# A change to a kernel

A Trainium2 kernel in Tile. Each change is traced through the code before it is run; then its result is given, and at the end why.

## The inputs

From the reference program:

~~~python
D_MODEL = 1024
BATCH = 1
SEQ = 1024
DEPTH = 1
N_SB_HEADS = 8
SB_HEAD_DIM = 64
SB_WIDTH = N_SB_HEADS * SB_HEAD_DIM
POOL_WINDOWS = (2, 4, 8, 16)
N_POOL_GROUPS = len(POOL_WINDOWS)
POOL_GROUP_DIM = 128
POOL_WIDTH = N_POOL_GROUPS * POOL_GROUP_DIM
MIX_WIDTH = SB_WIDTH + POOL_WIDTH
IN_PROJ_WIDTH = 3 * SB_WIDTH + POOL_WIDTH
Q_BLOCK = 128
N_EXPERT_GROUPS = 4
EXPERTS_PER_GROUP = 4
N_EXPERTS = N_EXPERT_GROUPS * EXPERTS_PER_GROUP
TOP_K_IN_GROUP = 2
EXPERT_HIDDEN = 512
DEEPNORM_ALPHA = (2.0 * DEPTH) ** 0.25
DEEPNORM_BETA = (8.0 * DEPTH) ** -0.25
LN_EPS = 1e-5
N_MOD = 6
kernel_name = "hybrid_stickbreak_pool_hmoe_deepnorm_adaln"
_drawn_inputs = setup_inputs
def setup_inputs(seed: int = 0) -> dict:
    key = jax.random.key(seed)
    ks = jax.random.split(key, 20)
    f32 = jnp.float32
    n = lambda k, shape, s: jax.random.normal(k, shape, f32) * s
    d = D_MODEL
    w_in = n(ks[4], (DEPTH, d, IN_PROJ_WIDTH), d ** -0.5)
    v_cols = jnp.zeros((IN_PROJ_WIDTH,), f32).at[2 * SB_WIDTH:3 * SB_WIDTH].set(1.0)
    w_in = w_in * (1.0 + (DEEPNORM_BETA - 1.0) * v_cols)
    return {
        "x": n(ks[0], (BATCH, SEQ, d), 1.0),
        "c": n(ks[1], (BATCH, d), 1.0),
        "w_ada": n(ks[2], (DEPTH, d, N_MOD * d), 0.1 * d ** -0.5),
        "b_ada": n(ks[3], (DEPTH, N_MOD * d), 0.01),
        "w_in": w_in,
        "w_pool": n(ks[5], (DEPTH, N_POOL_GROUPS, POOL_GROUP_DIM, POOL_GROUP_DIM), POOL_GROUP_DIM ** -0.5),
        "pool_scale": 1.0 + n(ks[6], (DEPTH, POOL_WIDTH), 0.05),
        "w_out": n(ks[7], (DEPTH, MIX_WIDTH, d), DEEPNORM_BETA * MIX_WIDTH ** -0.5),
        "ln1_g": 1.0 + n(ks[8], (DEPTH, d), 0.02),
        "ln1_b": n(ks[9], (DEPTH, d), 0.02),
        "w_router_group": n(ks[10], (DEPTH, d, N_EXPERT_GROUPS), d ** -0.5),
        "b_router_group": n(ks[11], (DEPTH, N_EXPERT_GROUPS), 0.01),
        "w_router_expert": n(ks[12], (DEPTH, d, N_EXPERTS), d ** -0.5),
        "b_router_expert": n(ks[13], (DEPTH, N_EXPERTS), 0.01),
        "w_gate": n(ks[14], (DEPTH, N_EXPERTS, d, EXPERT_HIDDEN), d ** -0.5),
        "w_up": n(ks[15], (DEPTH, N_EXPERTS, d, EXPERT_HIDDEN), DEEPNORM_BETA * d ** -0.5),
        "w_down": n(ks[16], (DEPTH, N_EXPERTS, EXPERT_HIDDEN, d), DEEPNORM_BETA * EXPERT_HIDDEN ** -0.5),
        "ln2_g": 1.0 + n(ks[17], (DEPTH, d), 0.02),
        "ln2_b": n(ks[18], (DEPTH, d), 0.02),
    }
def setup_inputs(seed=0):
    import zlib
    import numpy as np
    out = dict(_drawn_inputs(seed))
    spreads = {}
    factors = {'b_ada': 6.167,
     'pool_scale': 3.402,
     'ln1_g': 24.574,
     'ln1_b': 23.372,
     'b_router_group': 200.0,
     'b_router_expert': 200.0,
     'ln2_g': 23.757,
     'ln2_b': 23.998,
     'w_router_expert': 19.226,
     'w_router_group': 6.523,
     'w_gate': 5.814,
     'w_up': 5.431,
     'w_down': 5.434}
    for name, (base, spread) in spreads.items():
        noise = np.random.default_rng([zlib.crc32(name.encode()), seed]).standard_normal(out[name].shape)
        drawn = base * np.exp(spread * noise) if base else spread * noise
        out[name] = __import__('jax').numpy.asarray(drawn.astype(out[name].dtype))
    for name, factor in factors.items():
        out[name] = (out[name] * factor).astype(out[name].dtype)
    return out
~~~

## The kernel

This version passes the check below. Parts that the changes do not touch are left out, as marked.

~~~python
from contextlib import ExitStack
import numpy as np
import concourse.bass as bass
import concourse.tile as tile
from concourse import mybir
from concourse._compat import with_exitstack
F32 = mybir.dt.float32
F32R = mybir.dt.float32r
BF16 = mybir.dt.bfloat16
I32 = mybir.dt.int32
AF = mybir.ActivationFunctionType
OP = mybir.AluOpType
PSUM = bass.MemoryType.PSUM
DRAM = bass.MemoryType.DRAM
P = 128
S = 1024
D = 1024
NT = S // P
KC = D // P
HD = 64
HB = 64
QB = 32
QUARTER = tuple(slice(QB * q, QB * q + QB) for q in range(4))
PICK = (mybir.EngineType.Pool, lambda nc: nc.gpsimd)
HALF = (slice(0, HD), slice(HD, P))
TG = 2
NPAIR = 4
ALPHA = 2.0 ** 0.25
EPS = 1e-5
NE = 16
NCH = 24
GRP = 4
NG = NCH // GRP
NOTOK = 4096
NS = 2
ND = NE - NS
L2 = 1
L4 = 2
NB = 2
PY = 1
PT = 0.0
NFILL = 47
NSB = NFILL - 2
XN = "dppdpapp"
ADS = 1
XD = ()
SGD = 0
SGA = 1
WS = "vvvv"
PRE = 0
SPLIT = 800
NSP = 5
RB = 0
TB = 1
MT = 2
# ... lines 56 to 63 stand in the diff
ADA = (0, 2, 4, 6, 8, 11, 14, 17, 20)
AB = 6
WB = 3
XA0 = 4
WO = (4, 8)
WOP = (1, 3, 5, 7)
WL = (0, 0)
ULV = ()
# ... lines 72 to 79 stand in the diff
ORDERS = (UP, UP, DN, DN)
WINDOWS = (2, 4, 8, 16)
def row_bcast(ap, n, off=0):
    return bass.AP(tensor=ap.tensor, offset=ap.offset + off, ap=[[0, P], [1, n]])
@with_exitstack
def hybrid_layer(ctx: ExitStack, tc: tile.TileContext, x, c, w_ada, b_ada, w_qk, w_v, w_p, w_pool,
                 pool_scale, w_out, ln1_g, ln1_b, w_r, b_r, w_moe, ln2_g, ln2_b, eye, out):
    nc = tc.nc
    consts = ctx.enter_context(tc.tile_pool(name="consts", bufs=1))
    dram = ctx.enter_context(tc.tile_pool(name="dram", bufs=1, space=DRAM))
    pss = ExitStack()
    ps = pss.enter_context(tc.tile_pool(name="ps", bufs=2, space=PSUM))
    ybuf = dram.tile([S, D], F32, name="ybuf")
    u2d = dram.tile([S, D], F32, name="u2d")
    table = dram.tile([P * P, 2], F32, name="table")
    modrow = dram.tile([32, P], F32, name="modrow")
    nc.scalar.preload_act_table_set("sigmoid_and_others")
    diff = consts.tile([P, P], I32, name="diff")
    nc.gpsimd.iota(diff, pattern=[[1, P]], base=0, channel_multiplier=-1)
    ident = consts.tile([P, P], F32, name="ident")
    nc.sync.dma_start(ident, eye)
    tri = consts.tile([P, P], BF16, name="tri")
    nc.vector.tensor_scalar(tri, diff, 0.0, None, op0=OP.is_gt)
    maskb = consts.tile([P, P], BF16, name="maskb")
    nc.vector.tensor_scalar(maskb, tri, -1.0, 1.0e30, op0=OP.add, op1=OP.mult)
    identb = consts.tile([P, P], BF16, name="identb")
    nc.vector.tensor_scalar(identb, diff, 0.0, None, op0=OP.is_equal)
    zcol = consts.tile([P, 1], F32, name="zcol")
    nc.gpsimd.memset(zcol, 0.0)
    cnt_i = consts.tile([P, 16], I32, name="cnt_i")
# ... lines 110 to 113 left out
    sg = consts.tile([P, D], F32, name="sg")
    nhalf = consts.tile([P, 1], F32, name="nhalf")
    nc.gpsimd.memset(nhalf, -0.5)
    mod = consts.tile([P, 48], F32, name="mod")
# ... lines 118 to 121 left out
    def after(a, b, c=mybir.DependencyClass.NoSync):
        tc.add_manual_dep(b.ins, a.ins.name, mybir.DependencyInfo(c, mybir.DependencyReason.DATA), reason="order")
    def layer_norm_stats(src, st):
        bn = st.tile([P, 2, 6], F32, name="bn")
        for h in range(2):
            nc.vector.bn_stats(bn[:, h], src[:, h * 512:(h + 1) * 512])
        mv = st.tile([P, 2], F32, name="mv")
        nc.vector.bn_aggr(mv, bn.rearrange("p a b -> p (a b)"))
        rs = st.tile([P, 1], F32, name="rs")
        nc.vector.tensor_scalar(rs, mv[:, 1:2], EPS, None, op0=OP.add)
        nc.gpsimd.tensor_tensor(rs, rs, nhalf, op=OP.pow)
        return mv[:, 0:1], rs
    low, attn, ph = ExitStack(), ExitStack(), ExitStack()
    hold = ctx.enter_context(tc.tile_pool(name="hold", bufs=1))
    arena = hold.tile([P, 4, D], F32, name="arena")
    mixT = hold.tile([P, KC, S], F32, name="mixT")
    if True:
        up = ph.enter_context(tc.tile_pool(name="up", side="right", bufs=1))
        uh = up.tile([P, KC, S], F32R, name="uh")
        ul = up.tile([P, KC, S], F32R, name="ul")
        wi = ph.enter_context(tc.tile_pool(name="wi", side="right", bufs=2))
        sgl = [None]
        def load_w(src, raw=None, m="av"):
            raw_first = raw is not None
            if raw is None:
                raw = wi.tile([P, KC, P], F32, name="wraw", bufs=1)
            nc.sync.dma_start(raw, src)
            h = wi.tile([P, KC, P], F32R, name="wh")
            if m[0] == "a":
                ih = nc.scalar.activation(h, raw, AF.Copy)
                if raw_first and SGA:
                    after(sgl[0], ih)
            elif m[0] == "v":
                nc.vector.tensor_copy(h, raw)
            else:
                nc.gpsimd.tensor_copy(h, raw)
            l = wi.tile([P, KC, P], F32R, name="wl")
            (nc.vector if m[1] == "v" else nc.gpsimd).tensor_sub(l, raw, h)
            return h, l
        def evac_q(q):
            return lambda p, cs: nc.scalar.activation(q[:, cs], p, AF.Copy, scale=HD ** -0.5)
        def evac_k(k):
            return lambda p, cs: nc.scalar.activation(k[:, cs], p, AF.Copy)
        Q, K = {}, {}
        def new_q(cpair):
            qk = qk1 if cpair % 2 else qk0
            Q[cpair] = qk.tile([P, S], F32, name="q")
            return evac_q(Q[cpair])
        def new_k(cpair):
            qk = qk1 if cpair % 2 else qk0
            K[cpair] = qk.tile([P, S], F32, name="k")
            return evac_k(K[cpair])
        def ada(d, wt):
            nc.sync.dma_start(wt, w_ada[d])
            nc.vector.tensor_tensor_reduce(wt, wt, sg, 1.0, bada[:, d:d + 1], op0=OP.mult, op1=OP.add,
                                           accum_out=mod[:, d:d + 1])
        with ExitStack() as p1:
# ... lines 179 to 181 left out
            def v_mm(pv, i, k):
                ts = slice(i * P, (i + 1) * P)
# ... lines 184 to 186 left out
            def half_mm(k, n, zqk, pv):
                cs = slice(n * 512, (n + 1) * 512)
# ... lines 189 to 194 left out
            def modulate(k, n):
                cs = slice(n * 512, (n + 1) * 512)
                s1, h1 = mod[:, 8 + k:9 + k], mod[:, k:k + 1]
                nc.scalar.activation(uh[:, k, cs], xT[:, k, cs], AF.Identity, bias=h1, scale=s1)
                nc.vector.tensor_scalar(xT[:, k, cs], xT[:, k, cs], s1, h1, op0=OP.mult, op1=OP.add)
                (nc.vector if (k, n) in ULV else nc.gpsimd).tensor_sub(ul[:, k, cs], xT[:, k, cs], uh[:, k, cs])
            def accumulators():
                zqk, zv = ps.tile([P, 1024], F32, name="zz"), ps.tile([P, 1024], F32, name="zz")
                return zqk, [ps.tile([P, 512], F32, name="mm") for _ in range(2)] + [zv[:, :512], zv[:, 512:]]
            xT = mixT
            with ExitStack() as p0:
                adap = p0.enter_context(tc.tile_pool(name="adap", bufs=AB))
                st = p0.enter_context(tc.tile_pool(name="st", bufs=3))
                cc = st.tile([P, KC], F32, name="cc", bufs=1)
                nc.sync.dma_start(cc, c)
                sc = st.tile([P, KC], F32, name="sc", bufs=1)
                nc.scalar.activation(sc, cc, AF.Sigmoid)
                nc.vector.tensor_mul(sc, sc, cc)
                cb = adap.tile([P, KC, P], F32, name="wada")
                nc.vector.tensor_copy(cb, sc[:, :, None].to_broadcast([P, KC, P]))
# ... lines 215 to 219 left out
                else:
                    sgl[0] = nc.scalar.activation(sg, pz, AF.Copy)
                def x_tile(i):
                    xt = arena[:, i] if i < 4 else adap.tile([P, D], F32, name="wada")
                    nc.sync.dma_start(xt, x[i * P:(i + 1) * P])
                    mean, rs = layer_norm_stats(xt, st)
                    nb = st.tile([P, 1], F32, name="nb")
                    if XN[i] != "a":
                        nc.vector.tensor_scalar(nb, mean, -1.0, None, op0=OP.mult)
                        eng = nc.gpsimd if XN[i] == "p" else nc.vector
                        eng.tensor_scalar(xt, xt, nb, rs, op0=OP.add, op1=OP.mult)
                    else:
                        nc.vector.tensor_scalar(nb, mean, rs, -1.0, op0=OP.mult, op1=OP.mult)
                        nc.scalar.activation(xt, xt, AF.Identity, bias=nb, scale=rs)
                    for g in range(2):
                        pt = ps.tile([P, 4, P], F32, name="tr")
                        for j in range(4):
                            nc.tensor.transpose(pt[:, j], xt[:, (4 * g + j) * P:(4 * g + j + 1) * P], ident)
                        dst = xT[:, 4 * g:4 * g + 4, i * P:(i + 1) * P]
                        if (i, g) in XD:
                            nc.vector.tensor_copy(dst, pt)
                        else:
                            ev = nc.scalar.activation(dst, pt, AF.Copy)
                            if SGA:
                                after(sgl[0], ev)
# ... lines 245 to 255 left out
                for k in range(KC):
# ... lines 257 to 260 left out
                    ada(8 + k, arena[:, k % 4] if k >= 4 else adap.tile([P, D], F32, name="wada"))
                    ada(k, adap.tile([P, D], F32, name="wada"))
# ... lines 263 to 267 left out
                    nc.scalar.activation(wvh[:, k], wvr, AF.Copy)
                    nc.gpsimd.tensor_sub(wvl[:, k], wvr, wvh[:, k])
                    nc.vector.tensor_scalar(mod[:, 8 + k:9 + k], mod[:, 8 + k:9 + k], 1.0, None, op0=OP.add)
# ... lines 271 to 277 left out
            def evacuate(n, zqk, pv):
                cs = slice(n * 512, (n + 1) * 512)
                qe(zqk[:, :512], cs)
                ke(zqk[:, 512:], cs)
                for i in range(4):
                    nc.scalar.activation(V[:, :, 4 * n + i], pv[i].rearrange("p (c t) -> p c t", c=NPAIR), AF.Copy)
# ... lines 284 to 287 left out
            for k in range(KC):
                modulate(k, 1)
                half_mm(k, 1, zqk, pv)
                for d in range(16 + ADA[k], 16 + ADA[k + 1]):
                    ada(d, arena[:, d % 4])
# ... lines 293 to 296 left out
        NN = [attn.enter_context(tc.tile_pool(name="n0", bufs=1)).tile([P, 2, S], F32, name="N0")]
        pps = ExitStack()
        pp = pps.enter_context(tc.tile_pool(name="pp", bufs=1))
        NN.append(pp.tile([P, 2, S], F32, name="N1"))
        ST = {}
        behind_av = [None]
        def s1(cp, i):
            nk = S - i * P
            ts = slice(i * P, (i + 1) * P)
            cuts = (0, nk) if nk <= 512 else (0, nk // 2, nk)
            zs = []
            for c0, c1 in zip(cuts, cuts[1:]):
                z = ps.tile([P, 2, 512], F32, name="zz")[:, :, :c1 - c0]
                mid = max(P, (c1 - c0) // 2)
                for a, b in ((0, mid), (mid, c1 - c0)):
                    if a == b:
                        continue
                    for hd, r in enumerate(HALF):
                        mm = nc.tensor.matmul(z[:, hd, a:b], Q[cp][r, ts], K[cp][r, i * P + c0 + a:i * P + c0 + b],
                                              start=True, stop=c0 > 0 or a > 0)
                        if behind_av[0] is not None:
                            after(behind_av[0], mm)
# ... lines 319 to 322 left out
                zs.append((z, c0, c1))
            u = units.index((cp, i))
            ST[cp, i] = zs, arena[:, 2 * (u % 2):2 * (u % 2) + 2], NN[(u + 1) % 2 if u < 3 * NT else 0]
        def s1b(cp, i):
            nk = S - i * P
            zs, E, N = ST[cp, i]
            for z, c0, c1 in zs:
                n1 = min(c1, nk - 1)
                nc.scalar.activation(N[:, :, c0 + 1:n1 + 1], z[:, :, :n1 - c0], AF.Sigmoid, scale=-1.0)
                nc.scalar.activation(E[:, :, c0:c1], z, AF.Sigmoid)
        def s2(cp, i):
            nk = S - i * P
            zs, E, N = ST[cp, i]
            for hd in range(2):
                nc.vector.tensor_tensor_scan(N[:, hd, 1:nk], N[:, hd, 1:nk], zcol.to_broadcast([P, nk - 1]), 1.0,
                                             op0=OP.mult, op1=OP.add)
                nc.vector.tensor_mul(E[:, hd, 1:nk], E[:, hd, 1:nk], N[:, hd, 1:nk])
        def s4(cp, i):
            nb = NT - i
            E = ST.pop((cp, i))[1]
            ATs = [[], []]
            for hd in range(2):
                for g in range(0, nb, 4):
                    n = min(4, nb - g)
                    AT = ap.tile([P, 4, P], F32, name="AT", bufs=4)
                    ATs[hd].append(AT)
                    pt = ps.tile([P, 4, P], F32, name="tr")
                    for j in range(n):
                        nc.tensor.transpose(pt[:, j], E[:, hd, (g + j) * P:(g + j + 1) * P], ident)
# ... lines 352 to 453 left out
        for _ in fill:
# ... lines 455 to 458 left out
        pt = ps.tile([P, 512], F32, name="tr")
# ... lines 460 to 466 left out
    XG = [vrow[3], vrow[1], vrow[0]]
    G1R, SH2R, S2R, G2R = (row_bcast(modrow[:], D, r * D) for r in range(4))
    p3s = ExitStack()
    p3 = p3s.enter_context(tc.tile_pool(name="p3", side="right", bufs=1))
# ... lines 471 to 537 left out
        nc.vector.tensor_scalar(var, var, scale, EPS, op0=OP.mult, op1=OP.add)
        nc.gpsimd.tensor_tensor(var, var, nhalf, op=OP.pow)
    def square_sum(xt, nm):
        sq = p3.tile([P, 1], F32, name="sq", bufs=2)
        junk = p3.tile([P, D], BF16, name="junk")
        nc.scalar.activation(junk, xt, AF.Square, bias=nm, accum_out=sq)
        inv_std(sq, 1.0 / D)
        return sq
    def bn_sum(xt):
        bn = p3.tile([P, 2, 6], F32, name="bn")
        for h in range(2):
            nc.vector.bn_stats(bn[:, h], xt[:, h * 512:(h + 1) * 512])
        mv = p3.tile([P, 2], F32, name="mv", bufs=2)
# ... lines 551 to 554 left out
    def affine(xt, nm, rs, g, b, cut, order=lambda *a: None):
        v, p = slice(0, cut), slice(cut, D)
        order("d", nc.vector.scalar_tensor_tensor(xt[:, v], xt[:, v], nm, g[:, v], op0=OP.add, op1=OP.mult))
        nc.vector.scalar_tensor_tensor(xt[:, v], xt[:, v], rs, b[:, v], op0=OP.mult, op1=OP.add)
        order("p", nc.gpsimd.tensor_scalar(xt[:, p], xt[:, p], nm, rs, op0=OP.add, op1=OP.mult))
        nc.gpsimd.tensor_mul(xt[:, p], xt[:, p], g[:, p])
        nc.gpsimd.tensor_add(xt[:, p], xt[:, p], b[:, p])
# ... lines 562 to 571 left out
    def wout_mm(n):
# ... lines 573 to 582 left out
        for h in range(2):
# ... lines 584 to 592 left out
            nc.vector.scalar_tensor_tensor(xt[:, cs], xt[:, cs], ALPHA, pm, op0=OP.mult, op1=OP.add,
                                           accum_out=hs[:, h:h + 1])
            yield
        last = n == NT - 1
        if last:
            nm, rs = bn_sum(xt)
        else:
            nm = p3.tile([P, 1], F32, name="nm", bufs=2)
            nc.vector.tensor_scalar(nm, hs[:, 0:1], hs[:, 1:2], -1.0 / D, op0=OP.add, op1=OP.mult)
            rs = square_sum(xt, nm)
        affine(xt, nm, rs, g1, b1, SPLIT)
        sx = p3.tile([P, 1], F32, name="sx", bufs=2)
        nc.scalar.activation(AX, xt, AF.Copy, scale=ALPHA, accum_out=sx)
        nc.sync.dma_start(ybuf[ts], AX)
        if last:
            nm, rs = bn_sum(xt)
        else:
            nm = p3.tile([P, 1], F32, name="nm", bufs=2)
            nc.vector.tensor_scalar(nm, sx, -1.0 / (D * ALPHA), None, op0=OP.mult)
            rs = square_sum(xt, nm)
        affine(xt, nm, rs, sc2, h2, SPLIT)
        nc.sync.dma_start(u2d[ts], xt)
    turned = []
    def wout_tail(n):
# ... lines 617 to 619 left out
        for g in range(2):
            if n >= NT - 2:
                pt = ps.tile([P, KC, P], F32, name="zz")[:, :4]
            else:
                pt = ps.tile([P, 4, P], F32, name="tr")
            for j in range(4):
                nc.tensor.transpose(pt[:, j], xt[:, (4 * g + j) * P:(4 * g + j + 1) * P], ident)
            if g and n == NT - 1:
                nc.vector.tensor_copy(uT[:, 4 * g:4 * g + 4], pt)
            else:
                turned[:] = [nc.scalar.activation(uT[:, 4 * g:4 * g + 4], pt, AF.Copy)]
        pr = ps.tile([P, 512], F32, name="tr")
        for k in range(KC):
            q = slice(32 * (k % 4), 32 * (k % 4) + 32)
            nc.tensor.matmul(pr[q, :P], wr[:, k], uT[:, k], start=k < 4, stop=k >= KC - 4)
        nc.scalar.activation(rowsb, pr[:, :P], AF.Copy)
# ... lines 636 to 638 left out
        if n in batches:
            pending.append(route(*batches[n]))
            next(pending[-1])
    def route(j0, j1):
        n = j1 - j0
        last = n == 1
        js = slice(j0, j1)
        t = lambda name, *sh, dt=F32: p3.tile([P, n, *sh], dt, name=f"{name}{n}", tag=f"r_{name}")
        X = mybir.AxisListType.X
        def first_max(v, k, m, oh):
            full = [P, n, k, 4]
            nc.vector.tensor_reduce(m, v, axis=X, op=OP.max)
# ... lines 651 to 653 left out
            nc.vector.tensor_reduce(km, oh, axis=X, op=OP.max)
# ... lines 655 to 661 left out
        nc.vector.scalar_tensor_tensor(es, o1[:, :, 1:], -3.0e38, lg[:, :, 1:], op0=OP.mult, op1=OP.add)
        first_max(es, 4, m2, o2)
        for ch, o in enumerate((o1[:, :, 1:], o2)):
# ... lines 665 to 670 left out
        gx, gy, gs, ed = t("gx", 4), t("gy", 4), t("gs"), t("ed")
        nc.vector.tensor_sub(gx, lg[:, :, 0], m1[:, :, 0:1].to_broadcast([P, n, 4]))
        nc.scalar.activation(gy, gx, AF.Sigmoid, scale=-1.0)
# ... lines 674 to 676 left out
        nc.vector.tensor_reduce(gs, gx, axis=X, op=OP.add)
        nc.vector.reciprocal(gs, gs)
        nc.vector.tensor_sub(m2, m2, m1[:, :, 1:])
        nc.vector.tensor_mul(m2, m2, goh)
        nc.vector.tensor_reduce(ed, m2, axis=X, op=OP.add)
        w = pay[:, js, :, 1]
        for ch, sign in enumerate((-1.0, 1.0)):
            nc.scalar.activation(w[:, :, ch], ed, AF.Sigmoid, scale=sign)
        nc.vector.tensor_mul(w, w, gs[:, :, None].to_broadcast([P, n, 2]))
        if last:
            junk = p3.tile([P, D], BF16, name="junk").bitcast(F32)
            MP = junk[:, 3 * P:3 * P + 64].rearrange("p (c e k) -> p c e k", c=2, e=16)
            nc.vector.tensor_scalar(MP[..., 0], M[:, 0], tok[:, NT - j1:NT - j0], None, op0=OP.mult)
# ... lines 690 to 695 left out
        if last:
            yield place(pr, junk, MP, M[:, 0], j0)
            return
        R = p3.tile([P, D], BF16, name="junk").bitcast(F32)[:, :n * 16].rearrange("p (n e) -> p n e", e=16)
        v, vi, a = t("v", 2), t("vi", 2, dt=I32), t("a", 2, dt=I32)
        nc.vector.scalar_tensor_tensor(R, prv, 16.0, eidx[:, None, :].to_broadcast([P, n, 16]), op0=OP.mult, op1=OP.add)
        nc.vector.tensor_mul(M, M, R[:, :, None, :].to_broadcast([P, n, 2, 16]))
        nc.vector.tensor_reduce(v, M, axis=X, op=OP.add)
# ... lines 704 to 710 left out
        for j in range(j0, j1):
            for ch in range(2):
                st = nc.gpsimd.indirect_dma_start(
                    out=table[:], out_offset=bass.IndirectOffsetOnAxis(ap=slot[:, j, ch:ch + 1], axis=0),
                    in_=pay[:, j, ch], in_offset=None)
                for o in scatters:
                    tc.declare_no_dep(st.ins, o.ins, reason="slots are distinct")
                scatters.append(st)
# ... lines 719 to 722 left out
    def rank_experts(m):
# ... lines 724 to 726 left out
        g = p3.tile([P, D], BF16, name="junk").bitcast(F32)[0:1, :ND * ND].rearrange("p (a b) -> p a b", a=ND)
        full = [1, ND, ND]
        nc.vector.scalar_tensor_tensor(key, pc[0:1, NS:16], 16.0, eidx[0:1, NS:], op0=OP.mult, op1=OP.add)
        nc.vector.tensor_tensor(g, key[:, None, :].to_broadcast(full), key[:, :, None].to_broadcast(full), op=OP.is_gt)
        nc.vector.tensor_reduce(rank_of, g, axis=mybir.AxisListType.X, op=OP.add)
    def by_place(out, v, g):
# ... lines 733 to 736 left out
        with nc.allow_low_precision(reason="small integers"):
            nc.vector.tensor_reduce(out, g, axis=mybir.AxisListType.X, op=OP.add)
    placed = []
    def place(pr, junk, MP, M, i):
# ... lines 741 to 744 left out
        with nc.allow_low_precision(reason="ranks are small integers"):
            nc.vector.tensor_reduce(rank, M, axis=X, op=OP.add)
# ... lines 747 to 750 left out
        if not placed:
            placed.append(ps.tile([P, 512], F32, name="mm")[:, :2 * P].rearrange("p (s c) -> p s c", c=2))
        acc = placed[0]
        B = junk[:, P:3 * P].rearrange("p (b c) -> p b c", b=NT)
        hots = ((rowsb, t("hot", NT, 32)), (junk[:, :P], B))
        for ch, (A, B) in enumerate(hots):
# ... lines 757 to 765 left out
        return nc.vector.tensor_tensor(Ti[:, :, 0], acc[:, :, 0], Ti[:, :, 0], op=OP.add)
    NL, NH = 11, 3
    RAW = [arena[:, 2 * a:2 * a + 2].rearrange("p a (c n) -> p (a c) n", n=512) for a in range(2)]
    RAW += [mixT[:, 2 * a:2 * a + 2].rearrange("p a (c n) -> p (a c) n", n=512) for a in range(4)]
    def load_group(m):
        e, g = divmod(m, NG)
        gs = slice(g * GRP, (g + 1) * GRP)
        if e < NS:
            return nc.sync.dma_start(RAW[m % NL], w_moe[e, :, gs])
        r = nc.values_load(perm[0:1, e - NS:e - NS + 1], engines=[mybir.EngineType.SP], min_val=0, max_val=NE - 1)
        return nc.sync.dma_start(RAW[m % NL], w_moe[bass.ds(r, 1), :, gs].rearrange("o p c n -> (o p) c n"))
# ... lines 777 to 781 left out
    def advance_queue(n):
        while n > 0 and queue:
            if next(queue[0], queue) is queue:
# ... lines 785 to 787 left out
    def push(n):
        def gen():
            for i, _ in enumerate(wout_mm(n)):
                if i == RB and pending:
                    next(pending.pop(0))
# ... lines 793 to 798 left out
        queue.append(gen())
# ... lines 800 to 818 left out
    ring = moe.enter_context(tc.tile_pool(name="ring", bufs=1))
    RAW += [ring.tile([P, GRP, 512], F32, name=f"raw{i}") for i in range(len(RAW), NL)]
    LR = [ring.tile([P, GRP, 512], F32R, name=f"LR{i}") for i in range(NH)]
    HR = [ring.tile([P, GRP, 512], F32R, name=f"HR{i}") for i in range(NH)]
    XA = [[ring.tile([P, KC, P], F32R, name=f"xa{a}{i}") for i in range(2)] for a in range(2)]
    for m in range(6, NL):
        load_group(m)
    nc.gpsimd.memset(XG[0], 0.0)
    while pending:
        next(pending.pop(0))
    wout_tail(NT - 1)
    ready = next(pending.pop(0))
# ... lines 831 to 836 left out
    nc.vector.tensor_reduce(cntmax, pc[0:1, :16], axis=mybir.AxisListType.X, op=OP.max)
    nblk = consts.tile([1, 16], I32, name="nblk")
    nc.vector.tensor_scalar(nblk, cnt, P - 1, None, op0=OP.add)
# ... lines 840 to 842 left out
    ps = ctx.enter_context(tc.tile_pool(name="ps2", bufs=2, space=PSUM))
    act = moe.enter_context(tc.tile_pool(name="act", bufs=2))
    xb = act.tile([P, KC, HB], F32, name="xb", bufs=1)
    g2row = sg
    nc.sync.dma_start(g2row, G2R)
    gb = RAW[8].rearrange("p (r a) n -> p r (a n)", r=2)
    newest = {}
    def note(k, ins):
        newest[k] = ins
        return ins
    def split_group(s):
        m = NG * (s // NSP) + s % NSP
        r, l, h = RAW[m % NL], LR[s % NH], HR[s % NH]
        for a in range(2):
            cs = slice(2 * a, 2 * a + 2)
            rnd = note("a", nc.scalar.activation(h[:, cs], r[:, cs], AF.Copy))
            if s == 0:
                after(turned[0], rnd)
            sub = note("d", nc.vector.tensor_sub(l[:, cs], r[:, cs], h[:, cs]))
            if s < NH:
                after(ready, sub)
    TP = act.tile([P, 2, ND, 2], F32, name="TP", bufs=1)
    def slots(e, b, n):
        if e < NS:
            return Ti[:n, b * 16 + e, 0:1], T[:n, b * 16 + e, 1:2]
        return TP.bitcast(I32)[:n, b, e - NS, 0:1], TP[:n, b, e - NS, 1:2]
    def pick(e):
        r = nc.values_load(perm[0:1, e - NS:e - NS + 1], engines=[PICK[0]], min_val=0, max_val=NE - 1)
        src = Ti.rearrange("p (b e) c -> p b e c", e=16)[:, 0:2, bass.ds(r, 1)]
        PICK[1](nc).tensor_copy(TP.bitcast(I32)[:, :, e - NS:e - NS + 1], src)
    def gather(e, b, rows=P):
        return nc.gpsimd.indirect_dma_start(
            out=XG[2 if b else e % 2][:rows], out_offset=None, in_=u2d[:],
            in_offset=bass.IndirectOffsetOnAxis(ap=slots(e, b, rows)[0], axis=0),
# ... lines 877 to 887 stand in the diff
        for g in range(2):
            pt = ps.tile([P, 4, HB], F32, name="tr")
            for j in range(4):
                nc.tensor.transpose(pt[:, j], XG[2][:HB, (4 * g + j) * P:(4 * g + j + 1) * P], ident[:HB, :HB])
            note("a", nc.scalar.activation(xb[:, 4 * g:4 * g + 4], pt, AF.Copy))
    def behind(k, ins):
        if k in newest:
# ... lines 895 to 932 stand in the diff
            if i < NT:
                st.append(fin_stats(i, ys[i]))
                yield
            if i >= FL:
                fin_out(i - FL, ys[i - FL], *st[i - FL])
                yield
            if i < NT:
                st[i] = fin_rs(i, *st[i])
    sent = [[]]
# ... lines 942 to 948 stand in the diff
        if e + NS < NE:
            pick(e + NS)
        cnts = (P, HB)
        xa_h, xa_l = XA[e % 2]
        hts = []
        def raw(g, j):
            return RAW[(NG * e + g) % NL][:, j]
        def mm_split(o, xh, xl, s, j, first, end):
            tick()
            h, l = HR[s % NH][:, j], LR[s % NH][:, j]
            nc.tensor.matmul(o, xh, h, start=first, stop=False)
# ... lines 960 to 995 stand in the diff
                    split_ahead(s)
            return pg
        def tail_up(r):
            pg = ps.tile([P, 512], F32, name="mm", bufs=6)[:, :256]
            for k in range(KC):
                for q, qs in enumerate(QUARTER):
                    w = raw(2 * (q % 2) + k // GRP, k % GRP)[:, 256 * (q // 2):256 * (q // 2) + 256]
                    nc.tensor.matmul(pg[qs], xb[:, k, QUARTER[r]], w, start=k == 0, stop=k == KC - 1)
            s = act.tile([P, 256], F32, name="silut")
            note("a", nc.scalar.activation(s[HB:], pg[:HB], AF.Silu))
            note("d", nc.vector.tensor_mul(s[HB:], s[HB:], pg[HB:]))
            return s
        def tail_turn(s):
            pt = ps.tile([P, 2, P], F32, name="tr")
            for j in range(2):
                nc.tensor.transpose(pt[:, j, :HB], s[HB:, j * P:(j + 1) * P], ident[HB:, HB:])
            hh = act.tile([P, 2, P], F32, name="hh", bufs=4)[:, :, :HB]
            note("a", nc.scalar.activation(hh, pt[:, :, :HB], AF.Copy))
            return hh
        def tail_down(hh):
            py = ps.tile([P, 512], F32, name="mm", bufs=6)[:, :256]
            for k in range(4):
                h, j = divmod(k, 2)
                for q, qs in enumerate(QUARTER):
                    w = raw(4 + h, 2 * j + q // 2)[:, 256 * (q % 2):256 * (q % 2) + 256]
                    nc.tensor.matmul(py[qs], hh[:, j, QUARTER[h]], w, start=k == 0, stop=k == 3)
            return py
        def tail_out(r, py):
            rs, y = QUARTER[r], ytail
# ... lines 1025 to 1036 stand in the diff
            note("d", nc.vector.tensor_mul(s[:, :256], s[:, :256], pg[:, 256:]))
            return s
        def turn(s):
# ... lines 1040 to 1046 stand in the diff
            else:
                hh = act.tile([P, 2, P], F32, name="hh", bufs=4)
                note("a", nc.scalar.activation(hh, pt, AF.Copy))
            hts.append(hh)
        pys = []
        def down(g):
            for dh in range(2):
                if g == 0:
# ... lines 1055 to 1074 stand in the diff
            bn = act.tile([P, 4, 6], F32, name="bn4")
# ... lines 1076 to 1101 stand in the diff
        a1 = gated(pa1)
        t = {}
        with tc.If(n_e > P):
            prep_tail()
            t[0] = tail_up(0)
# ... lines 1107 to 1113 stand in the diff
        turn(a1)
        down(0)
# ... lines 1116 to 1125 stand in the diff
                tail_out(1, tail_down(tail_turn(t[1])))
        newest.clear()
        refill(range(NG * e + 4, NG * e + 6))
        send(1)
        sent.append(prev)
    def refill(ms):
        for m in ms:
            if m + NL < NE * NG:
                load_group(m + NL)
    g0 = gather(0, 0)
    for a in (1, 2):
        nc.gpsimd.memset(XG[a], 0.0)
    for s in range(NH):
        split_group(s)
    prep(0)
    ytail = act.tile([P, D], F32, name="ytail", bufs=1)
    nc.gpsimd.memset(ytail, 0.0)
    for e in range(NE):
        src = cnt[0:1, e:e + 1] if e < NS else cntp[0:1, e - NS:e - NS + 1]
        n_e = nc.values_load(src, min_val=0, max_val=S)
        if e == 0:
            scratch = act.tile([P, D], F32, name="y", bufs=1)[0:1, :2 * ND * ND].rearrange("p (r a b) -> p r a b", r=2, a=ND)
            for r, (o, v) in enumerate(((perm, eidx[0:1, NS:]), (cntp, cntf[:, NS:]))):
                calc = by_place(o, v, scratch[:, r])
                after(ready, next(calc))
                next(calc, None)
        expert(e, n_e)
    def overflow(e, b, done=None):
        idx = act.tile([P, 1], I32, name="oidx", bufs=1)
        gate = act.tile([P, 1], F32, name="ogate", bufs=1)
        col = bass.ds(b * 16 + e, 1)
# ... lines 1157 to 1160 left out
        xo = XG[0]
        nc.gpsimd.indirect_dma_start(out=xo, out_offset=None, in_=u2d[:],
                                     in_offset=bass.IndirectOffsetOnAxis(ap=idx[:, 0:1], axis=0),
                                     bounds_check=S - 1, oob_is_err=False)
        for g in range(NG):
            nc.sync.dma_start(RAW[g], w_moe[bass.ds(e, 1), :, g * GRP:(g + 1) * GRP].rearrange("o p c n -> (o p) c n"))
        xf = XG[2].rearrange("p (k t) -> p k t", t=P)
        for g in range(2):
            pt = ps.tile([P, 4, P], F32, name="tr")
            for j in range(4):
                nc.tensor.transpose(pt[:, j], xo[:, (4 * g + j) * P:(4 * g + j + 1) * P], ident)
            nc.scalar.activation(xf[:, 4 * g:4 * g + 4], pt, AF.Copy)
        hT = XG[1][:, :512].rearrange("p (f t) -> p f t", t=P)
        for half in range(2):
            pg = ps.tile([P, 512], F32, name="mm", bufs=6)
            for k in range(KC):
                nc.tensor.matmul(pg, xf[:, k], RAW[2 * half + k // GRP][:, k % GRP], start=k == 0, stop=k == KC - 1)
            sg_ = act.tile([P, 256], F32, name="silu")
            nc.scalar.activation(sg_, pg[:, :256], AF.Silu)
            nc.vector.tensor_mul(sg_, sg_, pg[:, 256:])
            pt = ps.tile([P, 2, P], F32, name="tr")
            for j in range(2):
                nc.tensor.transpose(pt[:, j], sg_[:, j * P:(j + 1) * P], ident)
            nc.scalar.activation(hT[:, 2 * half:2 * half + 2], pt, AF.Copy)
        y = act.tile([P, D], F32, name="y", bufs=1)
        for dh in range(2):
            cs = slice(dh * 512, (dh + 1) * 512)
            py = ps.tile([P, 512], F32, name="mm", bufs=6)
            for f in range(4):
                nc.tensor.matmul(py, hT[:, f], RAW[4 + f // 2][:, 2 * (f % 2) + dh], start=f == 0, stop=f == 3)
            nc.vector.scalar_tensor_tensor(y[:, cs], py, gate, g2row[:, cs], op0=OP.mult, op1=OP.mult)
        nc.gpsimd.indirect_dma_start(out=ybuf[:], out_offset=bass.IndirectOffsetOnAxis(ap=idx[:, 0:1], axis=0),
                                     in_=y, in_offset=None, bounds_check=S - 1, oob_is_err=False,
                                     compute_op=OP.add)
    top = nc.values_load(cntmax[0:1, 0:1], min_val=0, max_val=S)
    with tc.If(top > P + HB):
        with tc.For_i(0, NE, 1) as e:
            nb = nc.values_load(nblk[0:1, bass.ds(e, 1)], min_val=0, max_val=NT)
            with tc.For_i(2, nb, 1) as b:
                overflow(e, b)
            n_e = nc.values_load(cnt[0:1, bass.ds(e, 1)], min_val=0, max_val=S)
            with tc.If(n_e > P + HB):
                overflow(e, 1, slice(0, HB))
        newest.clear()
        e = nc.values_load(perm[0:1, ND - 1:ND], min_val=0, max_val=NE - 1)
        overflow(e, 0)
        overflow(e, 1, slice(HB, P))
        for i in range(NT):
            nc.sync.dma_start(YT[i], ybuf[i * P:(i + 1) * P])
        for _ in final(YT):
            pass
    moe.close()
def layouts(inp):
# ... lines 1214 to 1219 left out
    out["w_ada"] = f(w_ada.T.reshape(48, P, D))
# ... lines 1221 to 1227 left out
    out["w_out"] = f(np.asarray(inp["w_out"])[0].reshape(KC, P, D).transpose(1, 0, 2))
    for n in ("ln1_g", "ln1_b", "ln2_g", "ln2_b"):
        out[n] = f(inp[n])
    w_r = np.concatenate([np.asarray(inp["w_router_group"])[0], np.asarray(inp["w_router_expert"])[0]], axis=1)
# ... lines 1232 to 1234 left out
    wg, wu = (np.asarray(inp[n])[0].reshape(NE, KC, P, 2, 256) for n in ("w_gate", "w_up"))
    wd = np.asarray(inp["w_down"])[0].reshape(NE, 4, P, 2, 512)
    w_moe = np.empty((NE, P, NCH, 512), np.float32)
    gu = w_moe[:, :, :16].reshape(NE, P, 2, KC, 2, 256)
    gu[:, :, :, :, 0] = wg.transpose(0, 2, 3, 1, 4)
    gu[:, :, :, :, 1] = wu.transpose(0, 2, 3, 1, 4)
    w_moe[:, :, 16:] = wd.transpose(0, 2, 1, 3, 4).reshape(NE, P, 8, 512)
# ... lines 1242 to 1246 left out
def kernel(**inputs):
# ... lines 1248 to 1252 left out
    for name in _INS:
        a = lay[name]
        arrays[f"in_{name}_dram"] = a
        args.append(nc.dram_tensor(f"in_{name}_dram", a.shape, mybir.dt.from_np(a.dtype), kind="ExternalInput").ap())
    args.append(nc.dram_tensor("out_0_dram", (S, D), F32, kind="ExternalOutput").ap())
# ... lines 1258 to 1260 left out
    return np.ascontiguousarray(r.results[0]["out_0_dram"][::-1]).reshape(1, S, D)
~~~

## The check

Each version is built for the chip and then run in the instruction-level simulator with its race detector on. The run must end, and the outputs must be finite and agree with the reference within bounds. A version can fail by a data race, a semaphore race, a deadlock, NaN or inf, wrong values, a read of memory that it has not written, or a refusal by the build. The simulator fills memory that was never written with NaN and refuses most reads of bytes that still belong to an earlier tile. Tile gives a tile its slot at its first write; tiles of one tag take their slots in the order in which the code first writes them, while other ready work may be reordered; a deadlock over slots is found when the kernel is built.

## Change 1, to the kernel above

~~~diff
--- before.py
+++ after.py
@@ -56,8 +56,7 @@
 MP_ = 6
 TURNS = (0, 13, 1, 12, 2, 11, 3, 10, 4, 9, 5, 8, 6, 7)
 LS = 800
-BS1 = 14
-BR1 = 2
+BS1 = 2
 BS2 = 16
 BR2 = 2
 BATCH = ((1, 0), (3, 2), (5, 4), (6, 6), (7, 7))
@@ -72,8 +71,6 @@
 XL = ((), (), (4,), (5,), (6,), (), (7,), ())
 ADA2 = 2
 FILL = (3, "q1", "k1", 2, "q2", "k2", 1, "q3", 0, "k3")
-FS = 720
-FACT = (1, 3, 4, 5, 6, 7)
 FL = 2
 UP = tuple(range(8))
 DN = tuple(range(7, -1, -1))
@@ -877,11 +874,16 @@
             bounds_check=S - 1, oob_is_err=False)
     def prep(e):
         h, l = XA[e % 2]
+        if e == NE - 1:
+            xlast.append(ring.tile([P, KC, P], F32, name="xlast", tag="xa10"))
         for g in range(2):
             pt = ps.tile([P, 4, P], F32, name="tr")
             for j in range(4):
                 nc.tensor.transpose(pt[:, j], XG[e % 2][:, (4 * g + j) * P:(4 * g + j + 1) * P], ident)
             gs = slice(4 * g, 4 * g + 4)
+            if e == NE - 1:
+                note("a", nc.scalar.activation(xlast[0][:, gs], pt, AF.Copy))
+                continue
             note("a", nc.scalar.activation(h[:, gs], pt, AF.Copy))
             note("d", nc.vector.tensor_sub(l[:, gs], pt, h[:, gs]))
     def prep_tail():
@@ -895,38 +897,24 @@
             after(newest[k], ins)
     stores = []
     def fin_stats(i, y):
-        if i in FACT:
-            nm, var = mod[:, i:i + 1], mod[:, 8 + i:9 + i]
-            junk = act.tile([P, D], F32, name="y", bufs=1)
-            behind("a", nc.scalar.activation(junk, y, AF.Copy, scale=-1.0 / D, accum_out=nm))
-            behind("a", nc.scalar.activation(junk, y, AF.Square, bias=nm, accum_out=var))
-            return nm, var
-        bn = act.tile([P, 2, 6], F32, name="bn")
-        for h in range(2):
-            behind("d", nc.vector.bn_stats(bn[:, h], y[:, h * 512:(h + 1) * 512]))
-        mv = mod[:, 32 + 2 * i:34 + 2 * i]
-        nc.vector.bn_aggr(mv, bn.rearrange("p a b -> p (a b)"))
-        return mv[:, 0:1], mv[:, 1:2]
+        nm, var = mod[:, i:i + 1], mod[:, 8 + i:9 + i]
+        junk = XA[NE % 2][0].rearrange("p k t -> p (k t)")
+        behind("a", nc.scalar.activation(junk, y, AF.Copy, scale=-1.0 / D, accum_out=nm))
+        behind("a", nc.scalar.activation(junk, y, AF.Square, bias=nm, accum_out=var))
+        return nm, var
     def fin_rs(i, nm, var):
-        rs, nb = mod[:, 16 + i:17 + i], mod[:, 24 + i:25 + i]
-        if i in FACT:
-            nc.gpsimd.tensor_scalar(rs, var, 1.0 / D, EPS, op0=OP.mult, op1=OP.add)
-        else:
-            nc.gpsimd.tensor_scalar(rs, var, EPS, None, op0=OP.add)
-            nc.gpsimd.tensor_scalar(nm, nm, -1.0, None, op0=OP.mult)
+        rs = mod[:, 16 + i:17 + i]
+        nc.gpsimd.tensor_scalar(rs, var, 1.0 / D, EPS, op0=OP.mult, op1=OP.add)
         nc.gpsimd.tensor_tensor(rs, rs, nhalf, op=OP.pow)
-        nc.gpsimd.tensor_tensor(nb, nm, rs, op=OP.mult)
-        return nm, rs, nb
-    def fin_out(i, y, nm, rs, nb):
-        v, p = slice(0, FS), slice(FS, D)
-        behind("d", nc.vector.scalar_tensor_tensor(y[:, v], y[:, v], nm, gb[:, 0, v], op0=OP.add, op1=OP.mult))
-        nc.vector.scalar_tensor_tensor(y[:, v], y[:, v], rs, gb[:, 1, v], op0=OP.mult, op1=OP.add)
-        behind("a", nc.scalar.activation(y[:, p], y[:, p], AF.Identity, bias=nb, scale=rs))
-        nc.gpsimd.tensor_mul(y[:, p], y[:, p], gb[:, 0, p])
-        nc.gpsimd.tensor_add(y[:, p], y[:, p], gb[:, 1, p])
+        return nm, rs
+    def fin_out(i, y, nm, rs):
+        behind("d", nc.vector.scalar_tensor_tensor(y, y, nm, gb[:, 0], op0=OP.add, op1=OP.mult))
+        nc.vector.scalar_tensor_tensor(y, y, rs, gb[:, 1], op0=OP.mult, op1=OP.add)
         stores.append(nc.sync.dma_start(out[i * P:(i + 1) * P], y))
-    YT = [RAW[9 + a].rearrange("p (r a) n -> p r (a n)", r=2)[:, r] for a in range(2) for r in range(2)]
-    YT += [arena[:, r] for r in range(4)]
+    def row_tiles(t):
+        return [t.rearrange("p (r a) n -> p r (a n)", r=2)[:, r] for r in range(2)]
+    YT = [y for t in (RAW[9], RAW[10]) for y in row_tiles(t)]
+    xlast, ntail, bulk, outs = [], [], [], []
     def final(ys):
         st = []
         for i in range(NT + FL):
@@ -942,7 +930,7 @@
     def expert(e, n_e):
         newest.clear()
         stores.clear()
-        last = e == NE - 1
+        last, late = e == NE - 1, e >= NE - 2
         gather(e, 1, HB)
         if not last:
             gather(e + 1, 0)
@@ -960,36 +948,44 @@
             nc.tensor.matmul(o, xh, l, start=False, stop=False)
             nc.tensor.matmul(o, xl, h, start=False, stop=end)
         def split_ahead(s):
-            if s + NH < NE * NSP:
+            if s + NH < (NE - 1) * NSP:
                 split_group(s + NH)
         def whole_of_ybuf(ins):
             for o in sent[-1]:
                 after(o, ins, mybir.DependencyClass.Sync)
-        def rest(t):
+        def rest():
+            if not late:
+                return
             if not last:
-                return
-            if t == 0:
                 nc.sync.dma_start(gb[:, 0], row_bcast(ln2_g, D))
                 nc.sync.dma_start(gb[:, 1], row_bcast(ln2_b, D))
+                for i in range(2):
+                    YT.extend(row_tiles(ring.tile([P, GRP, 512], F32, name=f"yt{i}", tag=f"HR{i}")))
+                ntail.extend(row_tiles(ring.tile([P, GRP, 512], F32, name="ntail", tag="LR0")))
                 for i in range(NT):
                     whole_of_ybuf(nc.sync.dma_start(YT[i], ybuf[i * P:(i + 1) * P]))
-            if t == 1:
-                for b in range(2):
-                    whole_of_ybuf(nc.gpsimd.indirect_dma_start(
-                        out=XG[2 if b else e % 2][:cnts[b]], out_offset=None, in_=ybuf[:],
-                        in_offset=bass.IndirectOffsetOnAxis(ap=slots(e, b, cnts[b])[0], axis=0),
-                        bounds_check=S - 1, oob_is_err=False))
-        bulk, ticks = iter(final(YT)), [0]
+                bulk.append(iter(final(YT)))
+            for b in range(2):
+                whole_of_ybuf(nc.gpsimd.indirect_dma_start(
+                    out=XG[2 if b else e % 2][:cnts[b]], out_offset=None, in_=ybuf[:],
+                    in_offset=bass.IndirectOffsetOnAxis(ap=slots(e, b, cnts[b])[0], axis=0),
+                    bounds_check=S - 1, oob_is_err=False))
+        ticks = [0]
         def tick():
             ticks[0] += 1
             n = ticks[0] - BS1
-            if last and n >= 0 and n % BR1 == 0:
-                next(bulk, None)
+            if last and n >= 0 and n % 3 != 2:
+                next(bulk[0], None)
         def gate_up(half, mid=None):
             pg = ps.tile([P, 512], F32, name="mm", bufs=6)
             for k in range(KC):
                 s = NSP * e + 2 * half + k // GRP
-                mm_split(pg, xa_h[:, k], xa_l[:, k], s, k % GRP, k == 0, k == KC - 1)
+                if last:
+                    tick()
+                    nc.tensor.matmul(pg, xlast[0][:, k], raw(2 * half + k // GRP, k % GRP),
+                                     start=k == 0, stop=k == KC - 1)
+                else:
+                    mm_split(pg, xa_h[:, k], xa_l[:, k], s, k % GRP, k == 0, k == KC - 1)
                 if mid and k in mid:
                     mid[k]()
                 if k % GRP == GRP - 1:
@@ -1025,12 +1021,12 @@
             for q, qs in enumerate(QUARTER):
                 nc.scalar.activation(y[rs, 256 * q:256 * q + 256], py[qs], AF.Copy, scale=slots(e, 1, HB)[1][rs])
             nc.vector.tensor_mul(y[rs], y[rs], g2row[rs])
-            if last:
+            if late:
                 nc.vector.tensor_add(y[rs], y[rs], XG[2][rs])
                 bn = act.tile([P, 4, 6], F32, name="bn4")[rs]
                 for h in range(2):
                     nc.vector.bn_stats(bn[:, h], y[rs, h * 512:(h + 1) * 512])
-                norm_rows(y, rs, bn[:, :2])
+                norm_rows(y if last else ntail[0], y, rs, bn[:, :2])
         def gated(pg):
             s = act.tile([P, 512], F32, name="silu")
             note("a", nc.scalar.activation(s[:, :256], pg[:, :256], AF.Silu))
@@ -1040,7 +1036,7 @@
             pt = ps.tile([P, 2, P], F32, name="tr")
             for j in range(2):
                 nc.tensor.transpose(pt[:, j], s[:, j * P:(j + 1) * P], ident)
-            if not hts:
+            if not hts and not last:
                 hh = act.tile([P, 2, 2, P], F32R, name="hs")
                 note("a", nc.scalar.activation(hh[:, 0], pt, AF.Copy))
                 note("d", nc.vector.tensor_sub(hh[:, 1], pt, hh[:, 0]))
@@ -1055,20 +1051,26 @@
                     pys.append(ps.tile([P, 512], F32, name="mm", bufs=6))
                 for f in range(2):
                     k, w = 2 * g + f, raw(4 + g, 2 * f + dh)
-                    if g < NSP - 4:
+                    if g < NSP - 4 and not last:
                         mm_split(pys[dh], hts[g][:, 0, f], hts[g][:, 1, f], NSP * e + 4 + g, 2 * f + dh, k == 0, k == 3)
                     else:
                         tick()
                         nc.tensor.matmul(pys[dh], hts[g][:, f], w, start=k == 0, stop=k == 3)
         prev = []
         ys_ = {}
-        def norm_rows(y, rs, bn):
+        def norm_rows(o, y, rs, bn):
             mv = act.tile([P, 2], F32, name="mv")[rs]
             nc.vector.bn_aggr(mv, bn.rearrange("p a b -> p (a b)"))
             nc.vector.tensor_scalar(mv[:, 0:1], mv[:, 0:1], -1.0, None, op0=OP.mult)
             nc.vector.tensor_scalar(mv[:, 1:2], mv[:, 1:2], EPS, None, op0=OP.add)
             nc.gpsimd.tensor_tensor(mv[:, 1:2], mv[:, 1:2], nhalf[rs], op=OP.pow)
-            affine(y[rs], mv[:, 0:1], mv[:, 1:2], gb[rs, 0], gb[rs, 1], LS)
+            v, p = slice(0, LS), slice(LS, D)
+            nm, inv, g, b = mv[:, 0:1], mv[:, 1:2], gb[rs, 0], gb[rs, 1]
+            nc.vector.scalar_tensor_tensor(o[rs, v], y[rs, v], nm, g[:, v], op0=OP.add, op1=OP.mult)
+            nc.vector.scalar_tensor_tensor(o[rs, v], o[rs, v], inv, b[:, v], op0=OP.mult, op1=OP.add)
+            nc.gpsimd.tensor_scalar(o[rs, p], y[rs, p], nm, inv, op0=OP.add, op1=OP.mult)
+            nc.gpsimd.tensor_mul(o[rs, p], o[rs, p], g[:, p])
+            nc.gpsimd.tensor_add(o[rs, p], o[rs, p], b[:, p])
         def emit():
             y = ys_[0] = act.tile([P, D], F32, name="y", bufs=1)
             gate = slots(e, 0, P)[1]
@@ -1076,26 +1078,29 @@
             for dh, py in enumerate(pys):
                 ys = slice(dh * 512, dh * 512 + 512)
                 nc.vector.scalar_tensor_tensor(y[:, ys], py, gate, g2row[:, ys], op0=OP.mult, op1=OP.mult)
-                if last:
+                if late:
                     nc.vector.tensor_add(y[:, ys], y[:, ys], XG[e % 2][:, ys])
                     for q in range(ys.start, ys.stop, 256):
                         nc.vector.bn_stats(bn[:, q // 256], y[:, q:q + 256])
+            if not last:
+                send(0)
+            if late:
+                norm_rows(y if last else XG[e % 2], y, slice(0, P), bn)
             if last:
-                norm_rows(y, slice(0, P), bn)
+                send(0)
         def send(b):
             n = cnts[b]
             sc = nc.gpsimd.indirect_dma_start(
                 out=out if last else ybuf[:], out_offset=bass.IndirectOffsetOnAxis(ap=slots(e, b, n)[0], axis=0),
                 in_=ys_[b][:n], in_offset=None, bounds_check=S - 1, oob_is_err=False,
-                **({} if last else dict(compute_op=OP.add)))
-            for o in stores if last else ():
+                **({} if late else dict(compute_op=OP.add)))
+            for o in stores + outs if last else ():
                 after(o, sc, mybir.DependencyClass.Sync)
             for o in sent[-1]:
                 after(o, sc, mybir.DependencyClass.Sync)
             for o in prev:
                 tc.declare_no_dep(sc.ins, o.ins, reason="tokens of one expert are distinct")
             prev.append(sc)
-        rest(0)
         pa0 = gate_up(0)
         a0 = gated(pa0)
         pa1 = gate_up(1, {MT: lambda: turn(a0)})
@@ -1107,7 +1112,7 @@
             with tc.If(n_e > P + QB):
                 t[1] = tail_up(1)
         newest.clear()
-        rest(1)
+        rest()
         refill(range(NG * e, NG * e + 4))
         if not last:
             prep(e + 1)
@@ -1116,10 +1121,19 @@
         split_ahead(NSP * e + 4)
         down(1)
         ys_[1] = ytail
-        for _ in bulk if last else ():
-            pass
+        if last:
+            for _ in bulk[0]:
+                pass
+            for b, o_rows in enumerate((XG[(e - 1) % 2], ntail[0])):
+                sc = nc.gpsimd.indirect_dma_start(
+                    out=out, out_offset=bass.IndirectOffsetOnAxis(ap=slots(e - 1, b, cnts[b])[0], axis=0),
+                    in_=o_rows[:cnts[b]], in_offset=None, bounds_check=S - 1, oob_is_err=False)
+                for o in stores:
+                    after(o, sc, mybir.DependencyClass.Sync)
+                for o in outs:
+                    tc.declare_no_dep(sc.ins, o.ins, reason="tokens of one expert are distinct")
+                outs.append(sc)
         emit()
-        send(0)
         with tc.If(n_e > P):
             tail_out(0, tail_down(tail_turn(t[0])))
             with tc.If(n_e > P + QB):
~~~

### Trace

1. Hunks in order.
- Constants: `BS1` 14→2; `BR1`, `FS`, `FACT` go.
- `prep`: for e=15 a new F32 tile `xlast`, tag "xa10", pool `ring` (bufs=1), filled by ScalarE; no h/l split.
- `fin_stats`/`fin_rs`/`fin_out`: all tiles use ScalarE statistics; `junk` becomes `XA[0][0]` (F32R); `nb` goes; affine wholly on VectorE.
- `YT`: four rows from `RAW[9]`, `RAW[10]`; arena rows go.
- `expert`: `late` = e≥14.
- `split_ahead`: limit 80→75.
- `rest`: one call; at e=14 loads `gb`, makes `yt0`, `yt1` (tags "HR0", "HR1"), `ntail` (tag "LR0"), loads `YT`, makes `bulk`; at e=14 and 15 gathers `ybuf` rows into `XG`.
- `tick`: two of three ticks advance `bulk[0]`.
- `gate_up`, `turn`, `down`: plain F32 matmuls for e=15.
- `tail_out`, `norm_rows`, `emit`: normalise for both late experts, with an output operand `o`.
- `send`: no `compute_op` when late; waits on `outs`.
- End of `expert`: e=15 scatters `XG[0]` and `ntail[0]` into `out`.

2. `xlast` on tag "xa10". `XA[a][i]` is named `xa{a}{i}`, so "xa10" is `XA[1][0]`, 8·128·4 = 4096 B per partition, equal to `xlast`. Its last writer is `prep(13)`, its last reader `mm_split` in expert 13. In expert 15 `xa_h, xa_l = XA[1]` is bound but the `if last:` branch never reads it. `xlast` is first written in `prep(15)`, called in expert 14, both halves g=0,1, before `gate_up` of expert 15 reads it. The slot is free in time and no cycle forms.

3. Split ring. Groups s=0..74 are split: `split_ahead(71)` gives 74, and s=72 gives 75, refused. Expert 14 reads s=70,71 (half 0), 72,73 (half 1), 74 (`down(0)`), in slots 1,2,0,1,2. Expert 15 reads only `raw(...)`. Every group read is produced.

4. Can `yt0`, `yt1`, `ntail` wait on a later reader? `HR0`/`LR0` are last read at s=72, `HR1` at s=73, both inside `gate_up(1)` of expert 14, which precedes `rest()`. Group 74 uses `HR2`/`LR2`, untouched. Each new tile is 4·512·4 = 8192 B, the tag size. For their slots, the `YT[4..7]` loads wait only on accesses already written earlier. No slot deadlock, no SBUF growth.

5. RAW slots (NL=11, NG=6). Expert 14 has m=84..89, slots 7,8,9,10,0,1; expert 15 has m=90..95, slots 2..7. `gb` is `RAW[8]` (m=85), `YT[0..3]` are `RAW[9]`, `RAW[10]` (m=86,87). These groups are read by `split_group(71..73)` and by `tail_up`, all written before `rest()`. The last refill is m+11=95 at m=84, slot 7, so 8..10 are never reloaded. `tail_down` of expert 14 reads slots 0,1. The overwrite is safe.

6. `junk = XA[NE % 2][0]` is `XA[0][0]`, last read by expert 14's matmuls; `bulk[0]` first advances at tick 2 of expert 15. ScalarE writing an F32R tile is a legal producer form, as `nc.scalar.activation(h[:, gs], pt, AF.Copy)` writes the same tile. `accum_out` goes to F32 `mod`; whether it sums before the output rounding, the Trainium skill's page "ScalarE activation tables: per-element evaluation and per-set limits" answers: the accumulator adds the fp32 results. Nothing reads `junk`. `fin_out(i - FL, ..., *st[i - FL])` receives the pair `fin_rs` now returns, since `st[i]` is replaced two trips earlier.

7. Values for experts 14 and 15. `YT` holds `ybuf` after expert 13 (`whole_of_ybuf` on `sent[-1]`, Sync). Expert 14 gathers its rows from `ybuf`, adds its term, and `send(0)` overwrites those rows with the full sum, without add. `norm_rows(XG[0], y, ...)` writes elsewhere, so `y` stays intact for that scatter. Expert 15's gather waits on expert 14's sends and sees its term. Order into `out`: `stores`, then `outs` (Sync after `stores`), then expert 15's sends (Sync after `stores + outs`). A token in both experts ends with expert 15's row. `XG[0]` is regathered at e=14 after `prep(14)` read it; `XG[1]` at e=15 after `prep(15)`; `XG[2]` is read by expert 14's `tail_out` before `gather(15, 1, HB)`. The arithmetic is consistent.

8. Who writes `ntail[0]` before its first read? The only writer is `norm_rows(y if last else ntail[0], y, rs, bn[:, :2])` in `tail_out`, for e=14. It runs under `with tc.If(n_e > P):` for rows 0:32 and under `with tc.If(n_e > P + QB):` for rows 32:64. `rest()` has no memset. The reader is unconditional: `in_=o_rows[:cnts[b]]` with b=1 gives `ntail[0][:64]`. `ytail` has the same conditional writers and unconditional `send(1)`, and is covered by `nc.gpsimd.memset(ytail, 0.0)`; `ntail` has no such line. Its bytes are those of `LR0`, last written by `split_group(72)`.

9. Counts at run time. 1024 tokens × 2 choices = 2048 assignments over 16 experts, mean 128. All 64 rows are written only if `cntp[12]` > 160. `TURNS = (0, 13, 1, 12, ..., 6, 7)` with the ranking in `rank_experts` points to places 12 and 13 holding ranks 6 and 7 of 14, the middle of the ordering; the lines of `by_place` that apply it are left out. A middle-ranked expert above 160 would need seven experts carrying over 1120 assignments, and the skew from the scaled router biases pushes the median below the mean rather than above. So rows 32:64, and probably rows 0:32, stay unwritten. The scatter's source pattern names all 64 partitions, which then still belong to `LR0`: a refused read. Whether rows with an out-of-range index are read at the source, the Trainium skill does not say; `bounds_check` guards the `out` index, and the memset on `ytail` agrees with the source being read in full.

10. Build side of the same tile: its first write lies inside an `If`, its read outside. The earlier owner `LR0` is released by step 4 before that block, so no cycle follows from the printed lines.

11. Engines and PSUM. For e=15 `turn` takes the F32 `hh` branch twice (bufs=4, with two tail tiles), and `down` reads `hts[g][:, f]` with `start=k == 0`; operands are F32 on both sides. "mm" allocations are unchanged. Ticks in expert 15: 16+8 = 24; `final` yields 16 times, and the drain loop finishes any rest. The five GpSimd/VectorE lines of `norm_rows` write disjoint columns 0:800 and 800:1024, all operands starting on the same partition. `rest(0)`'s waits moved with its DMAs. The overflow path reloads all eight `YT`, which stay live.

12. Weighing. Steps 2–7 and 11 close. Step 8 stays open: `ntail[0][:64]` is read unconditionally while written only for a count above 160, which step 9 makes unlikely. The build should succeed, and the simulator should stop at the b=1 scatter in expert 15 on bytes still belonging to `LR0`. A pass needs a large count there or skipped source rows; a build refusal over the conditional first write is the lesser risk.

Verdict before the run: it reads memory that it has not written, or goes out of bounds (chance of passing: 27 in 100).

### Result

The version read memory that it had not written, or went out of bounds.

~~~text
RuntimeError: Attempt to read data for sbuf tensor ntail_9779 (id: 555) accessed memory that's potentially conflicting with
  - LR0_4272 (line 818, id: 383)
~~~

## Trying a fix

Step 8 found it: ntail_9779 is read by the b=1 scatter, while LR0_4272 (allocated at line 818) still owns bytes that the conditional `tail_out` left unwritten. An unconditional fill is needed between the tile's creation and the first `tail_out`; `rest()` is that place.

~~~diff
--- before.py
+++ after.py
@@ -963,4 +963,5 @@
                     YT.extend(row_tiles(ring.tile([P, GRP, 512], F32, name=f"yt{i}", tag=f"HR{i}")))
                 ntail.extend(row_tiles(ring.tile([P, GRP, 512], F32, name="ntail", tag="LR0")))
+                nc.gpsimd.memset(ntail[0], 0.0)
                 for i in range(NT):
                     whole_of_ybuf(nc.sync.dma_start(YT[i], ybuf[i * P:(i + 1) * P]))
~~~

The memset takes the LR0 slot after the matmuls of group 72 and before the conditional blocks, so all 64 scattered rows are written whatever the count. Rows without a token stay zero and should be dropped by `bounds_check`. It adds no tile. What remains open is what the stop hid: the order of the scatters into `out`, and the values of the last two experts. Both looked consistent in the trace, so a pass is likely. Chance of passing: 83 in 100.

The patched version passed the check.

The pass confirms that the unowned read is gone, and that the scatters into `out` and the last values suit these inputs; the patched version was not run on a chip. It cures the fault: 64 rows are now initialised. The fill covers all 128 and gives up no part of the change. The forecast's "Rows without a token stay zero" is too strong: `tail_out` writes blocks of 32 rows, tokenless ones included. That `bounds_check` drops them rests on left-out lines.

## Why change 1 failed

The deciding rule comes from the check: most reads of bytes still owned by an earlier tile are refused, and the scatter's read of `ntail[0]` is one of them. Before the change the only tail rows scattered outside an `If` were those of `ytail`, and its memset protected them. The fill does not make tokenless rows right; they are harmless only if their indices are dropped by `bounds_check=S - 1`. On a chip the stale bytes would likely be dropped the same way, but the fill of `table` is left out, so harm is not settled (not run).

The trace in hindsight. Step 8 decided it and holds. Step 9 rested on left-out lines of `by_place` and on a guess about routing skew; the result is consistent with a count of at most 160 but does not print it, nor whether rows 0:32 were written. The result settles one doubt: the build accepts a first write inside an `If` (step 10). It also suggests that the simulator checks the source rows whatever their index, but the indices of the unwritten rows are not printed. Steps 2 to 7 and 11 agree with the patched version's pass. The trace named no second fault, and the pass showed none.

To carry over. When a change adds a tile whose writers sit inside `tc.If` blocks and whose reader stands outside, check that on every path the writes before the reader cover everything that its access pattern names; an unconditional fill is one way. Do not count on a destination `bounds_check` on an indirect scatter to excuse the source rows.
